# A change to a kernel

A Trainium2 kernel in Tile. Each change is traced through the code before it is run; then its result is given, and at the end why.

## The inputs

From the reference program:

~~~python
D_MODEL = 1024
BATCH = 1
SEQ = 256
DEPTH = 1
ATT_HEADS = 8
ATT_HEAD_DIM = 128
ATT_WIDTH = ATT_HEADS * ATT_HEAD_DIM
MOBA_BLOCK = 256
MOBA_TOPK = 3
Q_CHUNK = 128
ROPE_THETA = 500000.0
ROPE_DIM = ATT_HEAD_DIM // 4
GDN_HEADS = 8
GDN_KDIM = 128
GDN_VDIM = 128
GDN_KWIDTH = GDN_HEADS * GDN_KDIM
GDN_VWIDTH = GDN_HEADS * GDN_VDIM
CONV_WIDTH = 4
GDN_CHUNK = 64
EPS = 1e-6
NEG = -1e30
IN_SPLITS = [ATT_WIDTH, ATT_WIDTH, ATT_WIDTH, ATT_WIDTH,
             GDN_KWIDTH, GDN_KWIDTH, GDN_VWIDTH, GDN_VWIDTH,
             GDN_HEADS, GDN_HEADS,
             D_MODEL, D_MODEL]
IN_COLS = int(sum(IN_SPLITS))
IN_OFFSETS = [int(o) for o in np.cumsum(IN_SPLITS)[:-1]]
PLE_DIM = 256
MLA_HEADS = 8
MLA_NOPE_DIM = 64
MLA_ROPE_DIM = 32
MLA_V_DIM = 64
Q_LORA_RANK = 384
KV_LORA_RANK = 256
SB_HEADS = 8
SB_HEAD_DIM = 64
MLA_WIDTH = MLA_HEADS * MLA_V_DIM
SB_WIDTH = SB_HEADS * SB_HEAD_DIM
MIX_WIDTH = MLA_WIDTH + SB_WIDTH
ROPE_THETA_2 = 10000.0
Q_BLOCK = 128
def setup_inputs(seed=0):
    out = dict(first_inputs(seed))
    for name, value in second_inputs(seed + 1).items():
        if name != "x":
            out[name + "_2"] = value
    return out
def setup_inputs(seed=0):
    import zlib
    import numpy as np
    out = dict(_drawn_inputs(seed))
    spreads = {}
    factors = {'b_router_2': 2.797, 'b_gu_2': 8.0, 'b_dn_2': 8.0, 'g_ple_2': 22.497}
    for name, (base, spread) in spreads.items():
        noise = np.random.default_rng([zlib.crc32(name.encode()), seed]).standard_normal(out[name].shape)
        drawn = base * np.exp(spread * noise) if base else spread * noise
        out[name] = __import__('jax').numpy.asarray(drawn.astype(out[name].dtype))
    for name, factor in factors.items():
        out[name] = (out[name] * factor).astype(out[name].dtype)
    return out
~~~

## The kernel

This version passes the check below. Parts that the changes do not touch are left out, as marked.

~~~python
from contextlib import ExitStack
import concourse.bass as bass
import concourse.tile as tile
from concourse import mybir
from concourse._compat import with_exitstack
F32 = mybir.dt.float32
F32R = mybir.dt.float32r
I32 = mybir.dt.int32
U32 = mybir.dt.uint32
AF = mybir.ActivationFunctionType
ALU = mybir.AluOpType
AX = mybir.AxisListType
P = 128
S = 256
D = 1024
# ... lines 16 to 18 left out
def _consts():
# ... lines 20 to 34 left out
    for s in LEVELS:
        even = np.array([j for j in range(P) if (j // s) % 2 == 0])[None, :]
        lv.append((r // s == even // s + 1))
    cols["levels"] = np.concatenate(lv, 1)
    half = 16
    inv = np.power(np.float32(500000.0), -np.arange(half, dtype=np.float32) * np.float32(2.0 / 32))
# ... lines 41 to 46 left out
    off, at = {}, 0
# ... lines 48 to 54 left out
def tile_net(ctx: ExitStack, tc: tile.TileContext, a: dict, dbg=None):
    nc = tc.nc
    V, A, G, T, SY = nc.vector, nc.scalar, nc.gpsimd, nc.tensor, nc.sync
    dbg = dbg or {}
    cst = ctx.enter_context(tc.tile_pool(name="cst", bufs=1))
    st = ctx.enter_context(tc.tile_pool(name="st", bufs=1))
    sm = ctx.enter_context(tc.tile_pool(name="sm", bufs=4))
    hres = cst.tile([P, 2, D], F32, name="hres")
    xsrc = a["x"][0].rearrange("(t p) d -> p t d", p=P)
    SY.dma_start(hres[:, 0], xsrc[:, 0])
    cuts = [0, _COFF["iota"][0], _COFF["ones"][0], _CARR.shape[1]]
    ctab = [cst.tile([P, cuts[i + 1] - cuts[i]], F32, name=f"C{i}") for i in range(2)]
    SY.dma_start(ctab[0], a["const"][:, :cuts[1]])
    def cc(k):
        o, n = _COFF[k]
# ... lines 70 to 109 stand in the diff
            r_ = raw[i] if i < len(raw) else rows_piece(W, i)
            if i < wide:
                hi, lo = r_ if isinstance(r_, tuple) else piece(None, 4, 512, r_)
                pcs.append([(hi[:, k], lo[:, k]) for k in range(4)])
            else:
                pcs.append([])
                for q in range(2):
                    h_ = w.tile([P, 2, 512], F32R, name="w4")
                    l_ = w.tile([P, 2, 512], F32R, name="w4")
                    split(h_, l_, r_[:, q * 1024:(q + 1) * 1024].rearrange("p (k n) -> p k n", k=2))
                    pcs[-1] += [(h_[:, k], l_[:, k]) for k in range(2)]
        for t in range(2):
            ts = slice(t * P, (t + 1) * P)
            for nh in range(2):
                ps = pp.tile([P, 512], F32, name=name)
                for k in range(8):
                    hi, lo = pcs[2 * nh + k // 4][k % 4]
                    T.matmul(ps, xh[:, k, ts], hi, start=k == 0, stop=False)
                    T.matmul(ps, xh[:, k, ts], lo, start=False, stop=False)
                    T.matmul(ps, xl[:, k, ts], hi, start=False, stop=k == 7)
                evac(t, nh, ps)
    def proj_tok_g(pp, w, xh, xl, nk, n, evac, raw=None):
        ps = [pp.tile([P, 512], F32, name="pm") for _ in range(2)]
        step = min(nk, 2048 // n)
        for k0 in range(0, nk, step):
            kc = min(step, nk - k0)
            hi, lo = piece(w[k0 * P:(k0 + kc) * P], kc, n, raw and raw[k0 // step])
            for t in range(2):
                ts = slice(t * P, (t + 1) * P)
                for k in range(kc):
                    first, last = k0 + k == 0, k0 + k == nk - 1
                    T.matmul(ps[t][:, :n], xh[:, k0 + k, ts], hi[:, k], start=first, stop=False)
                    T.matmul(ps[t][:, :n], xh[:, k0 + k, ts], lo[:, k], start=False, stop=False)
                    T.matmul(ps[t][:, :n], xl[:, k0 + k, ts], hi[:, k], start=False, stop=last)
# ... lines 144 to 147 left out
    def proj_tok_first(pp, w, xh, xl, n, evac, between, raw=(None, None)):
        step = 2048 // n
        pcs = [piece(w[k0 * P:min(k0 + step, 8) * P], min(step, 8 - k0), n, raw[k0 // step]) for k0 in (0, step)]
        for t in range(2):
            ts = slice(t * P, (t + 1) * P)
            ps = pp.tile([P, 512], F32, name="pm")
            for k in range(8):
                hi, lo = (x_[:, k % step] for x_ in pcs[k // step])
                T.matmul(ps[:, :n], xh[:, k, ts], hi, start=k == 0, stop=False)
                T.matmul(ps[:, :n], xh[:, k, ts], lo, start=False, stop=False)
                T.matmul(ps[:, :n], xl[:, k, ts], hi, start=False, stop=k == 7)
# ... lines 159 to 161 left out
    def proj_T_g(pp, w, xh, xl, nk, evac, raw=None):
        ps = [pp.tile([P, 512], F32, name="pm") for _ in range(2)]
        for k0 in range(0, nk, 4):
            hi, lo = piece(w[k0 * P:(k0 + 4) * P], 4, 512, raw and raw[k0 // 4])
            for b in range(2):
                for j in range(2):
                    ns = slice((2 * b + j) * P, (2 * b + j + 1) * P)
                    o = ps[b][:, j * 256:(j + 1) * 256]
                    for k in range(4):
                        first = k0 + k == 0 and j == 0
                        last = k0 + k == nk - 1 and j == 1
                        T.matmul(o, hi[:, k, ns], xh[:, k0 + k], start=first, stop=False)
                        T.matmul(o, hi[:, k, ns], xl[:, k0 + k], start=False, stop=False)
                        T.matmul(o, lo[:, k, ns], xh[:, k0 + k], start=False, stop=last)
# ... lines 176 to 179 left out
    def drain(g):
        for _ in g:
# ... lines 182 to 186 left out
    def together(fill, gens, per=2.5):
        gens = list(gens)
        while True:
            alive = []
            for g in gens:
                for r in g:
                    alive.append(g)
                    break
            gens = alive
            t = 0.0
            while fill is not None and (t < per or not gens):
                r = next(fill, None)
                if r is None:
# ... lines 200 to 202 left out
                else:
                    gens.append(r)
            if fill is None and not gens:
                return
    class Pool:
        def __init__(self, pool, **bufs):
            self.pool, self.bufs = pool, bufs
        def tile(self, shape, dt, name):
            return self.pool.tile(shape, dt, name=name, bufs=self.bufs[name])
    class Pair:
        def __init__(self, w):
            self.t = [w.tile([P, 4, S], F32R, name="w4") for _ in range(2)]
        def __getitem__(self, key):
            _, c, sl = key if len(key) == 3 else (*key, slice(None))
            return self.t[c // 4][:, c % 4, sl]
        def part(self, c0, n, sl=slice(None)):
# ... lines 219 to 226 stand in the diff
        def part(self, c0, n, sl=slice(None)):
            return self.t[:, c0:c0 + n, sl]
    class View:
        def __init__(self, pair, c0):
            self.p, self.c0 = pair, c0
# ... lines 232 to 239 left out
    def transpose(out, in_):
        k = in_.shape[0]
        T.transpose(out, in_, ident[:k, :k])
# ... lines 243 to 246 left out
    def split(hi, lo, src, by=None):
        A.copy(hi, src)
        (by or V).tensor_tensor(lo, src, hi.bitcast(F32), ALU.subtract)
# ... lines 250 to 252 left out
    SY.dma_start(v0, a["pre_norm_w"].rearrange("o (c p) -> (o c) p", p=P))
    SY.dma_start(hres[:, 1], xsrc[:, 1])
# ... lines 255 to 258 left out
    def norm_T(wk, pm, x, gname, xh, xl, tiles=(0, 1)):
        us = {}
        for t in tiles:
            ss = sm.tile([P, 1], F32, name="n_ss")
            u = us[t] = wk.tile([P, D], F32, name="w4")
            A.activation(u, x[:, t], AF.Square, accum_out=ss)
            r = rsqrt(ss, 1, 1.0 / D, EPS, "n_r")
            V.tensor_scalar(u, x[:, t], r[:, :1], None, ALU.mult)
        for t in tiles:
            for b in range(2):
                ps = pm.tile([P, 4, P], F32, name="pm")
# ... lines 270 to 273 left out
                ts = slice(t * P, (t + 1) * P)
                split(xh.part(4 * b, 4, ts), xl.part(4 * b, 4, ts), uT)
    def softmax_T(wk, pm, heads, qT, kT, scale, normalise, res):
# ... lines 277 to 286 left out
                ps = pm.tile([P, per, kn], F32, name="pm")
# ... lines 288 to 301 left out
        PT = []
        dst = [wk.tile([P, 4, P], F32, name="w2") for _ in range(3)]
        for i, (pr, k0) in enumerate(((p0, 0), (p1, 0), (p1, P))):
            ps = pm.tile([P, 4, P], F32, name="pm")
# ... lines 306 to 318 left out
    keep = Pool(ctx.enter_context(tc.tile_pool(name="keep", bufs=1)), w4=4)
    ORDER = "01kstvo"
    cp = ctx.enter_context(ExitStack())
    pp = cp.enter_context(tc.tile_pool(name="pp", bufs=4, space=bass.MemoryType.PSUM))
    with ExitStack() as c1:
        wk = c1.enter_context(tc.tile_pool(name="wk", bufs=1))
        pm = c1.enter_context(tc.tile_pool(name="ps", bufs=4, space=bass.MemoryType.PSUM))
# ... lines 326 to 329 left out
        ps = pm.tile([P, P], F32, name="pm")
        transpose(ps[:, :8], v0)
        V.tensor_copy(vT[:, :8], ps[:, :8])
        xh = Pair(w)
        xl = Pair(w)
        norm_T(w, pm, x, "pre_norm_w", xh, xl)
        ctab.append(wk.tile([P, cuts[3] - cuts[2]], F32, name="C2"))
# ... lines 337 to 340 left out
        rows = [("conv_w", 96), ("gdn_norm_w", 1), ("g_cq_2", 3), ("g_ckv_2", 2),
                ("g_out_mla_2", 4), ("g_out_sb_2", 4), ("g_attn_2", 8), ("g_ple_2", 8)]
        vr = wk.tile([P, P], F32, name="vrow1")
        at = 0
        for n, k in rows:
            voff[n] = 8 + at
            src = a[n]
            src = src.rearrange("o t (c p) -> (o t c) p", p=P) if n == "conv_w" else src.rearrange("o (c p) -> (o c) p", p=P)
            SY.dma_start(vr[at:at + k], src)
            at += k
        ps = pm.tile([P, P], F32, name="pm")
# ... lines 352 to 396 left out
        def decays():
            hi, lo = piece(w_in[:, 8192:8208], 8, 16)
            ps = pp.tile([16, 256], F32, name="pm")
# ... lines 400 to 407 left out
            ps = pm.tile([P, 2, 16], F32, name="pm")
# ... lines 409 to 423 left out
            ps = pm.tile([P, 4, 8], F32, name="pm")
# ... lines 425 to 434 left out
        def conv_half(hh, res):
            for i in range(3):
                cv = w.tile([P, 4, S], F32, name="w4")
                def ev(b, ps, i=i, cv=cv):
# ... lines 439 to 460 left out
            ps = pm.tile([P, 4, P], F32, name="pm")
# ... lines 462 to 466 left out
        def gdn_half(hh, cq, ck, cv):
            hs = slice(hh * 4, hh * 4 + 4)
# ... lines 469 to 509 left out
                    ps = pm.tile([P, 2, 2, P], F32, name="pm")
# ... lines 511 to 526 left out
            for li, s in enumerate(LEVELS):
                ev = [Ts[t].rearrange("p h (b o s) -> p h b o s", o=2, s=s)[:, :, :, 0] for t in range(2)]
                ys, pss = [], []
                for t in range(2):
                    ps = pm.tile([P, 4, 64], F32, name="pm")
# ... lines 532 to 539 left out
                        ps = pm.tile([P, 4, 64], F32, name="pm")
# ... lines 541 to 545 left out
                    ps = pm.tile([P, 4, 64], F32, name="pm")
# ... lines 547 to 595 left out
        def attn_proj(hh, tok):
            for i, nm in enumerate("qkv"):
                z = w.tile([P, 2, 4, P], F32, name="w4")
                def ev(t, ps, z=z, nm=nm):
# ... lines 600 to 607 left out
        def attn_half(hh, tok):
# ... lines 609 to 618 left out
            PT, _ = res[0]
# ... lines 620 to 625 left out
            ps = pm.tile([P, 4, P], F32, name="pm")
# ... lines 627 to 631 left out
        def z_half(base, hh, res):
            sz = w.tile([P, 4, S], F32, name="w4")
            def ev(b, ps):
# ... lines 635 to 639 left out
        def gate_half(br, hh, res):
            gt = w.tile([P, 4, S], F32, name="w4")
            def ev(b, ps):
# ... lines 643 to 670 left out
        for br, (sz, wn) in enumerate(((sza, "w_branch_a"), (szb, "w_branch_b"))):
# ... lines 672 to 675 left out
            for hh in range(2):
                def ev(b, ps, br=br, hh=hh):
# ... lines 678 to 695 left out
        def ev(t, nh, ps):
# ... lines 697 to 709 left out
        xh = Pair(keep)
        xl = Pair(keep)
# ... lines 712 to 739 left out
                ps = pm.tile([P, 4, P], F32, name="pm")
# ... lines 741 to 746 left out
        def lora(g):
            def ev(t, ps):
# ... lines 749 to 763 left out
                    ps = pm.tile([P, 4, P], F32, name="pm")
# ... lines 765 to 772 left out
                ps = pm.tile([P, 4, 64], F32, name="pm")
# ... lines 774 to 781 left out
        def stick(g, qsT, ksT):
# ... lines 783 to 787 left out
            for par in range(2):
                rs = slice(64 * par, 64 * par + 64)
                hs = slice(2 * par, 2 * par + 2)
                z0 = pm.tile([P, 2, S], F32, name="pm")
                z1 = pm.tile([P, 2, P], F32, name="pm")
# ... lines 793 to 798 left out
                for z, sp, ls in ((z0, sp0[:, hs], ls0[:, hs]), (z1, sp1[:, hs], ls1[:, hs])):
# ... lines 800 to 802 left out
                    zz = w.tile([P, 2, S], F32, name="w2")[:, :, :z.shape[2]]
# ... lines 804 to 813 left out
                ps = pm.tile([P, 2, S], F32, name="pm")
# ... lines 815 to 819 left out
            ps = pm.tile([P, 4, P], F32, name="pm")
# ... lines 821 to 827 left out
            for t in range(2):
                ps = pm.tile([P, 4, 64], F32, name="pm")
                for j in range(4):
                    hs = slice((4 * g + j) * 64, (4 * g + j) * 64 + 64)
# ... lines 832 to 837 left out
        wo, pcs, acc, turned, ready, vs = [], [], [], [], [], []
        def out_T(src, t, c0_, gname):
# ... lines 840 to 846 left out
            ps = pm.tile([P, 4, P], F32, name="pm")
# ... lines 848 to 852 left out
            split(mh.part(c0_, 4, ts), ml.part(c0_, 4, ts), uT)
        def out_part(t, nh, hi, lo, c0_):
            ts = slice(t * P, (t + 1) * P)
            mh, ml = turned
            ps = acc[2 * t + nh]
            for k in range(4):
                T.matmul(ps, mh[:, c0_ + k, ts], hi[:, k], start=c0_ + k == 0, stop=False)
                T.matmul(ps, mh[:, c0_ + k, ts], lo[:, k], start=False, stop=False)
                T.matmul(ps, ml[:, c0_ + k, ts], hi[:, k], start=False, stop=c0_ + k == 7)
        def out_first():
            while len(ready) < 2:
                yield 0.0
            turned.extend(Pair(keep) for _ in range(2))
# ... lines 866 to 868 left out
            pcs.extend(piece(None, 4, 512, w_) for w_ in wo[:2])
            acc.extend(pp.tile([P, 512], F32, name="pm") for _ in range(4))
# ... lines 871 to 873 left out
        def fill2():
            proj_tok_first(pp, w_in2[:, 0:384], xh, xl, 384, lambda t, ps: A.copy(cq[:, t], ps),
                           lambda: norm_T(w, pm, hres, "g_attn_2", xh, xl, (1,)))
            yield latent(cq, 384, 0, "g_cq_2")
            yield from proj_tok_g(pp, w_in2[:, 384:672], xh, xl, 8, 288, lambda t, ps: A.copy(ckv[:, t], ps))
# ... lines 879 to 882 left out
            yield from proj_T_g(pp, w_in2[:, 672:1184], xh, xl, 8, lambda b, ps: A.activation(qsT[:, 2 * b:2 * b + 2], ps, AF.Copy, scale=SC))
            for c_ in ORDER:
                if c_ == "0":
                    yield from lora(0)
                    yield mla(0)
                elif c_ == "1":
                    yield from lora(1)
                    yield mla(1)
                elif c_ == "k":
                    yield from proj_T_g(pp, w_in2[:, 1184:1696], xh, xl, 8, lambda b, ps: A.copy(ksT[:, 2 * b:2 * b + 2], ps))
                elif c_ == "v":
                    v_ = w.tile([P, 2, 512], F32, name="w4")
                    yield from proj_tok_g(pp, w_in2[:, 1696:2208], xh, xl, 8, 512, lambda t, ps: A.copy(v_[:, t], ps))
                    vs.append(v_)
                elif c_ == "s":
                    yield stick(0, qsT, ksT)
# ... lines 899 to 904 stand in the diff
        for t in range(2):
# ... lines 906 to 918 stand in the diff
    wdn = a["w_dn_2"].rearrange("o e d f -> (o e d) f")
    EMB = 12
    def pieces(units):
# ... lines 922 to 942 stand in the diff
            if not r:
                r.append(nc.values_load(ap, engines=[mybir.EngineType.SP], min_val=0, max_val=NE - 1) * D)
            return r[0]
        return row
    with ExitStack() as c3:
        kp = c3.enter_context(tc.tile_pool(name="kp", bufs=1))
# ... lines 949 to 962 left out
        bguT = kp.tile([P, NE, 16], F32, name="bguT")
        lgs = [kp.tile([P, NE], F32, name="lg", bufs=2) for _ in range(2)]
        m8 = [kp.tile([P, 8], F32, name="m8", bufs=2) for _ in range(2)]
# ... lines 966 to 969 left out
        def place(i):
            col = lambda x, y: lambda t: (x if i < NS else y)[:, t, i:i + 1]
            bias = lambda: bguT[:, i]
            v = [col(vm_, vp)] + [lambda t: vo[:, t:t + 1]] * (i == DBL)
            return dict(v=v, g=col(gate, gp), bias=lambda: bguT[:, i],
                        row=(lambda: i * D) if i < NS else in_register(eidi[0:1, i:i + 1]))
        def unit(ps_, i):
            return dict(places=ps_, at=i)
        def kind(b):
            return "pair" if len(b["places"]) == 2 else "double" if len(b["places"][0]["v"]) == 2 else "single"
        def rows_of(b):
            return [(v, p["g"]) for p in b["places"] for v in p["v"]]
        with ExitStack() as c4:
            wk = c4.enter_context(tc.tile_pool(name="wk3", bufs=1))
            pm = c4.enter_context(tc.tile_pool(name="pm3", bufs=4, space=bass.MemoryType.PSUM))
            gmo = wk.tile([P, D], F32, name="gmo")
            SY.dma_start(gmo, a["g_moe_2"].broadcast_to([P, D]))
            brt = wk.tile([P, NE], F32, name="brt")
            SY.dma_start(brt, a["b_router_2"].broadcast_to([P, NE]))
            wr = wk.tile([P, 8, NE], F32, name="wr")
            SY.dma_start(wr, a["w_router_2"][0].rearrange("(k p) e -> p k e", p=P))
# ... lines 991 to 999 stand in the diff
                if len(units[-1]["places"]) == 1 and len(units) > 1 and DBL not in (i, i - 1):
                    units[-1]["places"].append(places[i])
# ... lines 1002 to 1008 stand in the diff
            ssq = sm.tile([P, 2, 2], F32, name="po_ss")
            def turn(t, b):
                hs = slice(b * 512, b * 512 + 512)
                V.tensor_tensor(us[t][:, hs], hres[:, t, hs], gmo[:, hs], ALU.mult)
                ps = pm.tile([P, 4, P], F32, name="pm")
                for j in range(4):
                    transpose(ps[:, j], us[t][:, (4 * b + j) * P:(4 * b + j + 1) * P])
                A.copy(uTs[t][:, 4 * b:4 * b + 4], ps)
                sq = wk.tile([P, 512], F32, name="sq")
                A.activation(sq, hres[:, t, hs], AF.Square, accum_out=ssq[:, t, b:b + 1])
                if b:
                    s1 = sm.tile([P, 1], F32, name="po_s1")
                    V.tensor_tensor(s1, ssq[:, t, 0:1], ssq[:, t, 1:2], ALU.add)
                    rr.append(rsqrt(s1, 1, 1.0 / D, EPS, "n_r"))
            def choose(t):
                lg = lgs[t]
                ps = pm.tile([P, NE], F32, name="pm")
# ... lines 1026 to 1029 left out
                f8 = wk.tile([P, 8], F32, name="f8", bufs=2)
                V.max(m8[t], lg)
                V.max_index(i8, m8[t], lg)
                V.tensor_copy(f8, i8)
# ... lines 1034 to 1044 stand in the diff
                for t in range(2):
                    out_part(t, nh, *rest[nh], 4)
                    o = hres[:, t, nh * 512:nh * 512 + 512]
                    V.tensor_tensor(o, o, acc[2 * t + nh], ALU.add)
                    late.append((t, nh))
                    if len(late) > 1:
                        turn(*late.pop(0))
            turn(*late.pop(0))
            if "h2" in dbg:
                SY.dma_start(dbg["h2"].rearrange("(t p) d -> p t d", p=P), hres)
# ... lines 1055 to 1057 left out
            ps = pm.tile([P, 3, NE], F32, name="pm")
# ... lines 1059 to 1066 left out
            for t in range(2):
                ut.append(keep.tile([P, D], F32, name="w4"))
# ... lines 1069 to 1097 left out
        def changes():
# ... lines 1099 to 1111 left out
            x3 = wk.tile([P, NE, 16], F32, name="sw", bufs=4)
            V.tensor_tensor(x3, bguT, bc(o0, 16), ALU.mult)
            e = kp.tile([P, 16], F32, name="e16")
            V.tensor_reduce(e, x3.rearrange("p e c -> p c e"), AX.X, ALU.add)
            V.tensor_tensor(x3, bc(o0, 16), bm(bguT[:, DBL], NE), ALU.mult)
            V.tensor_tensor(bguT, bguT, bc(n0, 16), ALU.mult)
            V.tensor_tensor(bguT, bguT, x3, ALU.add)
            V.tensor_copy(bguT[:, DBL], e)
# ... lines 1120 to 1138 left out
        wk = c3.enter_context(tc.tile_pool(name="wk4", bufs=1))
        ph = c3.enter_context(tc.tile_pool(name="ph", bufs=4, space=bass.MemoryType.PSUM))
        pm = c3.enter_context(tc.tile_pool(name="pm4", bufs=4, space=bass.MemoryType.PSUM))
        def mm(*x_, **y_):
            return tc.keep_in_program_order(T.matmul(*x_, **y_))
        def turn_(out, in_):
            k = in_.shape[0]
            return tc.keep_in_program_order(T.transpose(out, in_, ident[:k, :k]))
        def gather(b):
            vs = [v for v, _ in rows_of(b)]
            nb = len(vs)
            dd = wk.tile([P, 2, 2, 64], F32, name="dd", bufs=2)
            for t in range(2):
                for i in range(nb):
                    V.tensor_scalar(dd[:, t, i], iota, vs[i](t), None, ALU.is_equal)
            b["xs"] = wk.tile([P, 8, P], F32, name="xs", bufs=2)
            n = nb * 64
            yield
# ... lines 1157 to 1163 stand in the diff
                yield
        def scatter_rows(b):
            dg = wk.tile([P, 2, 2, 64], F32, name="dg", bufs=1)
            rs = rows_of(b)
# ... lines 1168 to 1172 left out
            ps = pm.tile([P, 2, P], F32, name="pm")
            for t in range(2):
                turn_(ps[:, t], dg[:, t].rearrange("p a s -> p (a s)"))
# ... lines 1176 to 1180 left out
        def activation(b, z):
            kd = kind(b)
            n = 1 if kd == "single" else 2
            m = 8 // n
            if z < n:
                gl = []
# ... lines 1187 to 1194 stand in the diff
                            turn_(ps[:, c_], h)
                    gl.append(ps)
                for i in range(2):
                    ps = gl[i]
                    g = gl[i] = wk.tile([P, m, 64 * n], F32, name="sw", bufs=4)
                    cs = slice(i * 8 + z * m, i * 8 + z * m + m)
                    if kd == "pair":
                        bi = bguT[:, b["at"]:b["at"] + 2, cs].rearrange("p e c -> p c e")
                        bi = bi[:, :, :, None].broadcast_to([P, m, 2, 64])
                        V.tensor_tensor(g.rearrange("p c (e s) -> p c e s", e=2), ps.rearrange("p c (e s) -> p c e s", e=2), bi, ALU.add)
                    else:
                        V.tensor_tensor(g, ps, bc(b["places"][0]["bias"]()[:, cs], 64 * n), ALU.add)
# ... lines 1207 to 1215 left out
                b["act"].append(act)
                yield
        def gated(b, yp, room):
            b["y"] = yh, yl = [wk.tile([P, D], F32R, name=nm, bufs=nb) for nm, nb in (room or (("yh", 1), ("yl", 1)))]
            for n_ in range(2):
                ns = slice(n_ * 512, n_ * 512 + 512)
                A.activation(yh[:, ns], yp[n_], AF.Copy, scale=b["gs"])
                V.scalar_tensor_tensor(yl[:, ns], yp[n_], b["gs"], yh[:, ns].bitcast(F32), ALU.mult, ALU.subtract)
        def combine(b, tiles=(0, 1)):
            for t in tiles:
                pss = [pm.tile([P, 512], F32, name="pm") for _ in range(2)]
                for nh in range(2):
                    ns = slice(nh * 512, nh * 512 + 512)
                    for i, y in enumerate(b["y"]):
                        mm(pss[nh], b["oh"][:, t], y[:, ns], start=i == 0, stop=i == 1)
                for nh in range(2):
                    o = hres[:, t, nh * 512:nh * 512 + 512]
# ... lines 1233 to 1260 stand in the diff
                    sl = slice(j * 512, j * 512 + 512)
                    if kd == "double":
                        mm(o, x(None, chunk), ws[0][:, z, sl], start=chunk == 0, stop=chunk == nchunks - 1)
                        continue
                    for i in range(2):
                        if kd == "pair":
# ... lines 1267 to 1274 stand in the diff
            def start(g):
                next(g, None)
                todo.append(g)
# ... lines 1278 to 1281 left out
            def after(i):
                todo.extend(f(nxt) for f in more.get(i, ()))
# ... lines 1284 to 1287 left out
            for i in range(n + 1):
                if i < n:
                    b = units[i]
                    kd = kind(b)
# ... lines 1292 to 1303 stand in the diff
                        (V.tensor_copy if j // 2 else A.copy)(b["hs"][j // 2][:, j % 2 * 512:j % 2 * 512 + 512], hp[j])
                    for u_ in units[i + 2:i + 3] if i else units[1:3]:
                        start(gather(u_))
                    sc = scatter_rows(b)
                    next(sc)
                    todo += [activation(b, 0), sc, activation(b, 1)]
                if i:
                    b = units[i - 1]
                    kd = kind(b)
                    act = b["act"]
                    m = 8 // len(act)
                    half = lambda t_, c_: t_[:, c_ % m]
# ... lines 1316 to 1325 stand in the diff
                        done.append(b)
                    else:
                        todo.append(combine(b))
# ... lines 1329 to 1332 left out
        def load_biases(nxt):
            bdn.extend(wk.tile([P, 512], F32, name="bdn", bufs=2) for _ in range(2))
# ... lines 1335 to 1337 left out
        def biases(nxt):
            gT = wk.tile([P, 2, P], F32, name="gT")
            ps = pm.tile([P, 2, P], F32, name="pm")
            for t in range(2):
                turn_(ps[:NE, t], gate[:, t])
            V.tensor_copy(gT[:NE], ps[:NE])
            yield
            for nh in range(2):
                for t in range(2):
                    ns = slice(nh * 512, nh * 512 + 512)
                    ps = pm.tile([P, 512], F32, name="pm")
                    mm(ps, gT[:NE, t], bdn[nh][:NE], start=True, stop=True)
                    V.tensor_tensor(hres[:, t, ns], hres[:, t, ns], ps, ALU.add)
                    yield
        bdn, nov = [], []
        def blocks(nxt):
# ... lines 1354 to 1362 stand in the diff
                    cur = wk.tile([P, 2, 2], F32, name="cur")
                    oh = wk.tile([P, NE], F32, name="oh")
                    x1 = wk.tile([P, NE], F32, name="x1")
                    bs = wk.tile([P, 2], F32, name="bs")
                    jf = wk.tile([P, 1], F32, name="jf")
                    V.tensor_copy(jf, iota16[:, bass.ds(jv, 1)])
# ... lines 1369 to 1384 left out
                    ej = nc.values_load(ji[0:1, 1:2], engines=[mybir.EngineType.SP], min_val=0, max_val=NE - 1)
                    bi = bias_of(ej)
                    one = [unit([dict(row=lambda: ej * D, v=[lambda t: cur[:, 0, t:t + 1]],
# ... lines 1388 to 1395 stand in the diff
            nc.gpsimd.dma_start(emb[0], a["p_2"][0, 0].rearrange("(t p) d -> p t d", p=P))
            yield
        def embed(nxt):
            pt = emb[0]
            w_ = nxt()
# ... lines 1401 to 1407 stand in the diff
            pv.extend(keep.tile([P, D], F32, name="w4") for _ in range(2))
            for t in range(2):
                for nh in range(2):
                    ps = pm.tile([P, 512], F32, name="pm")
                    for k in range(2):
                        mm(ps, pT[:, k, t * P:(t + 1) * P], w_[:, k, nh * 512:nh * 512 + 512], start=k == 0, stop=k == 1)
                    A.copy(pv[t][:, nh * 512:nh * 512 + 512], ps)
                    yield
        first = [lambda nxt, g=g: g() for g in (chosen, gates, changes, overflow)]
        last = run(units, order, ready, {-1: first, 2: [load_biases], 3: [biases], 4: [blocks], 6: [load_embed], EMB - 1: [embed]})
# ... lines 1418 to 1432 stand in the diff
            s1 = sm.tile([P, 1], F32, name="po_s1")
            V.tensor_tensor(s1, ssq[:, t, 0:1], ssq[:, t, 1:2], ALU.add)
            return rsqrt(s1, 1, 1.0 / D, EPS, "n_r")
        for t in range(2):
            ts = slice(t * P, (t + 1) * P)
            drain(combine(last, (t,)))
            for b in range(2):
                ps = pm.tile([P, 4, P], F32, name="pm")
                for j in range(4):
                    transpose(ps[:, j], hres[:, t, (4 * b + j) * P:(4 * b + j + 1) * P])
                uT = wk.tile([P, 4, P], F32, name="sw", bufs=4)
                V.tensor_tensor(uT, ps, bc(vecs("g_ple_2", 4 * b, 4), P), ALU.mult)
                split(xh.part(4 * b, 4, ts), xl.part(4 * b, 4, ts), uT)
            for b in range(2):
                sg = wk.tile([P, 512], F32, name="sw", bufs=4)
# ... lines 1448 to 1454 stand in the diff
            ns = slice(nh * 512, nh * 512 + 512)
            o = hres[:, t, ns]
            sg = wk.tile([P, 512], F32, name="sw", bufs=4)
# ... lines 1458 to 1461 left out
            og[nh] = wk.tile([P, D], F32, name="hs", bufs=2)[:, :512]
# ... lines 1463 to 1466 left out
            for b in range(2):
# ... lines 1468 to 1472 left out
                SY.dma_start(a["out"][0, t * P:(t + 1) * P, b * 512:b * 512 + 512], o)
        proj_rows(ph, None, None, xh, xl, ev, gate_w, 4, "ph")
_INS = ["x", "pre_norm_w", "w_in", "conv_w", "a_log", "dt_bias", "gdn_norm_w", "w_branch_a", "w_branch_b", "w_out",
        "post_norm_w", "p_2", "positions_2", "w_in_2", "g_attn_2", "g_cq_2", "w_uq_2", "g_ckv_2", "w_ukv_2",
        "g_out_mla_2", "g_out_sb_2", "w_o_2", "g_moe_2", "w_router_2", "b_router_2", "w_gu_2", "b_gu_2", "w_dn_2",
        "b_dn_2", "g_ple_2", "w_ple_gate_2", "w_ple_proj_2", "g_final_2"]
def kernel(**inputs):
# ... lines 1480 to 1486 stand in the diff
        arrays[f"in_{name}_dram"] = v
        aps[name] = nc.dram_tensor(f"in_{name}_dram", v.shape, mybir.dt.from_np(v.dtype), kind="ExternalInput").ap()
    aps["out"] = nc.dram_tensor("out_0_dram", (1, S, D), F32, kind="ExternalOutput").ap()
# ... lines 1490 to 1493 left out
~~~

## The check

Each version is built for the chip and then run in the instruction-level simulator with its race detector on. The run must end, and the outputs must be finite and agree with the reference within bounds. A version can fail by a data race, a semaphore race, a deadlock, NaN or inf, wrong values, a read of memory that it has not written, or a refusal by the build. The simulator fills memory that was never written with NaN and refuses most reads of bytes that still belong to an earlier tile. Tile gives a tile its slot at its first write; tiles of one tag take their slots in the order in which the code first writes them, while other ready work may be reordered; a deadlock over slots is found when the kernel is built.

## Change 1, to the kernel above

~~~diff
--- before.py
+++ after.py
@@ -70,40 +70,29 @@
         i = max(i for i in range(3) if cuts[i] <= o)
         return ctab[i][:, o - cuts[i]:o - cuts[i] + n]
     ident = cc("ident")
-    RAW, HL = 3, 2
-    raws = [(st, "raw", RAW)]
-    parts = [(st, HL)]
-    count = [0, 0]
-    def slots():
-        return sum(n_ for _, _, n_ in raws)
-    def load(src, kc, n, pool=None, rows="(k p) n -> p k n"):
-        if pool is None:
-            i = count[0] % slots()
-            count[0] += 1
-            for pool, name, nb in raws:
-                if i < nb:
-                    break
-                i -= nb
-        else:
-            (pool, nb), name = pool, "raw"
-        raw = pool.tile([P, 2048], F32, name=name, bufs=nb)
-        SY.dma_start(raw[:, :kc * n].rearrange("p (k n) -> p k n", k=kc), src.rearrange(rows, p=P))
+    RAW, HL = 2, 2
+    half = [None]
+    def load(src, kc, n, raw=None):
+        if raw is None:
+            if half[0] is None:
+                t = st.tile([P, 2, 2048], F32, name="raw", bufs=RAW)
+                raw, half[0] = t[:, 0], t[:, 1]
+            else:
+                raw, half[0] = half[0], None
+        SY.dma_start(raw[:, :kc * n].rearrange("p (k n) -> p k n", k=kc), src.rearrange("(k p) n -> p k n", p=P))
         return raw
-    def piece(src, kc, n, raw=None, by=None):
+    def piece(src, kc, n, raw=None, room=None):
         if raw is None:
             raw = load(src, kc, n)
-        i = count[1] % sum(n_ for _, n_ in parts)
-        count[1] += 1
-        pool, nb = parts[0] if i < parts[0][1] else parts[1]
-        hi = pool.tile([P, 2048], F32R, name="whi", bufs=nb)
-        lo = pool.tile([P, 2048], F32R, name="wlo", bufs=nb)
+        pool, name, nb = room or (st, "hl", HL)
+        t = pool.tile([P, 2, 2048], F32R, name=name, bufs=nb)
         m = kc * n
-        split(hi[:, :m], lo[:, :m], raw[:, :m], by)
-        v = lambda t: t[:, :m].rearrange("p (k n) -> p k n", k=kc)
-        return v(hi), v(lo)
-    def rows_piece(W, i, pool=None):
+        split(t[:, 0, :m], t[:, 1, :m], raw[:, :m])
+        v = lambda t_: t_[:, :m].rearrange("p (k n) -> p k n", k=kc)
+        return v(t[:, 0]), v(t[:, 1])
+    def rows_piece(W, i, raw=None):
         nh, k0 = i // 2, (i % 2) * 4
-        return load(W[k0 * P:(k0 + 4) * P, nh * 512:(nh + 1) * 512], 4, 512, pool)
+        return load(W[k0 * P:(k0 + 4) * P, nh * 512:(nh + 1) * 512], 4, 512, raw)
     def proj_rows(pp, w, W, xh, xl, evac, raw=(), wide=2, name="pm"):
         pcs = []
         for i in range(4):
@@ -219,8 +208,7 @@
             assert c0 // 4 == (c0 + n - 1) // 4
             return self.t[c0 // 4][:, c0 % 4:c0 % 4 + n, sl]
     class Room:
-        def __init__(self):
-            t = st.tile([P, 2048], F32R, name="raw", bufs=RAW)
+        def __init__(self, t):
             self.t = t.rearrange("p (c s) -> p c s", c=8)
         def __getitem__(self, key):
             return self.t[key]
@@ -899,6 +887,7 @@
                 elif c_ == "t":
                     yield stick(1, qsT, ksT)
                 else:
+                    half[0] = None
                     wo.extend(rows_piece(a["w_o_2"][0], i) for i in (0, 2, 1, 3))
                     yield out_first()
         together(fill2(), [])
@@ -906,13 +895,16 @@
             out_T(osb, t, 4, "g_out_sb_2")
         for t in range(2):
             out_part(t, 1, *pcs[1], 0)
-        count[1] = 0
         rest = [piece(None, 4, 512, wo[2])]
-        count[0] = 0
     RAW2 = 4
     raw2 = ctx.enter_context(tc.tile_pool(name="raw2", bufs=1))
-    raws += [(raw2, "raw", RAW2), (raw2, "whi", 2), (raw2, "wlo", 2), (st, "whi", HL), (st, "wlo", HL)]
-    parts.append((raw2, 2))
+    early, later = (st, "raw", RAW), (raw2, "raw", RAW2)
+    rooms = [early] + [later] * RAW2 + [early] + [(st, "hl", HL)] * HL
+    count = [0]
+    def room(dt=F32):
+        pool, name, nb = rooms[count[0] % len(rooms)]
+        count[0] += 1
+        return pool.tile([P, 4096], dt, name=name, bufs=nb)
     NE = 32
     NJ = 15
     wgu = a["w_gu_2"].rearrange("o e d f -> (o e d) f")
@@ -922,21 +914,26 @@
         for i in range(len(units) + 1):
             if i < len(units):
                 rs = [p["row"]() for p in units[i]["places"]]
-                for k in range(8):
+                for k in range(4):
                     for r in rs:
-                        yield wgu[bass.ds(r + k * P, P)], 1, 2 * D, "(k p) n -> p k n"
+                        yield wgu[bass.ds(r + k * 2 * P, 2 * P)], 2, 2 * D
             if i:
                 rs = [p["row"]() for p in units[i - 1]["places"]]
-                for q in range(4):
+                for q in range(2):
                     for r in rs:
-                        yield wdn[bass.ds(r + q * 2 * P, 2 * P)], 2, D, "(p k) n -> p k n"
+                        yield wdn[bass.ds(r + q * 4 * P, 4 * P)], 4, D
             if i == EMB:
-                yield a["w_ple_proj_2"][0], 2, D, "(k p) n -> p k n"
-    def ahead_or_none(order):
-        for src, kc, m, rows in order:
-            return load(src, kc, m, None, rows), kc, m
-    def ahead(order, n, pool=None):
-        return [(load(src, kc, m, pool, rows), kc, m) for src, kc, m, rows in (next(order) for _ in range(n))]
+                yield a["w_ple_proj_2"][0], 2, D
+    def ahead(order, n):
+        r = []
+        for src, kc, m in order:
+            raw = room()
+            v = raw[:, :kc * m].rearrange("p (k n) -> p k n", k=kc)
+            SY.dma_start(v, src.rearrange("(p k) n -> p k n", p=P))
+            r.append(v)
+            if len(r) == n:
+                break
+        return r
     def in_register(ap):
         r = []
         def row():
@@ -991,9 +988,8 @@
             sums = wk.tile([P, 2, P], F32, name="sums")
             SY.dma_start(sums, a["const"][:, cuts[2]:cuts[2] + 2 * P].rearrange("p (a b) -> p a b", a=2))
             ones, ustr = sums[:, 0], sums[:, 1]
-            brs = [wk.tile([P, 2 * P], F32, name="br", bufs=2) for _ in range(2)]
-            for g in range(2):
-                SY.dma_start(brs[g], a["b_gu_2"][0].rearrange("e (q f) -> (e q) f", f=2 * P)[g * P:(g + 1) * P])
+            brs = wk.tile([P, 4 * P], F32, name="br")
+            SY.dma_start(brs, a["b_gu_2"][0].rearrange("e (q f) -> (e q) f", f=4 * P))
             places = [place(i) for i in range(NE)]
             units = [unit(places[:1], 0)]
             for i in range(1, NE):
@@ -1002,7 +998,7 @@
                 else:
                     units.append(unit([places[i]], i))
             order = pieces(units)
-            ready = ahead(order, RAW + RAW2 + 4)
+            ready = ahead(order, len(rooms))
             rr, ut = [], []
             us = [wk.tile([P, D], F32, name="u", bufs=2) for _ in range(2)]
             uTs = [wk.tile([P, 8, P], F32, name="uT", bufs=2) for _ in range(2)]
@@ -1034,11 +1030,10 @@
                 V.tensor_scalar(sel[:, t], iota32, f8[:, 0:1], None, ALU.is_equal)
                 for k in range(1, 4):
                     V.scalar_tensor_tensor(sel[:, t], iota32, f8[:, k:k + 1], sel[:, t], ALU.is_equal, ALU.add)
-            for g in range(2):
-                ps = pm.tile([P, 2, P], F32, name="pm")
-                for k in range(2):
-                    transpose(ps[:, k], brs[g][:, k::2])
-                A.copy(bguT[:, g * 16:(g + 1) * 16].rearrange("p e (q k) -> p k (e q)", k=2), ps)
+            ps = pm.tile([P, 4, P], F32, name="pm")
+            for k in range(4):
+                transpose(ps[:, k], brs[:, k::4])
+            A.copy(bguT.rearrange("p e (q k) -> p k (e q)", k=4), ps)
             late = []
             rest.append(piece(None, 4, 512, wo[3]))
             for nh in range(2):
@@ -1157,7 +1152,8 @@
             for z in range(2):
                 ps = pm.tile([P, 4, P], F32, name="pm")
                 for c_ in range(4):
-                    ds_ = slice((4 * z + c_) * P, (4 * z + c_ + 1) * P)
+                    k, j = divmod(4 * z + c_, 2)
+                    ds_ = slice(k * 2 * P + j, (k + 1) * 2 * P, 2)
                     for t in range(2):
                         mm(ps[:, c_, :n], ut[t][:, ds_], dd[:, t, :nb], start=t == 0, stop=t == 1)
                 A.copy(b["xs"][:, 4 * z:4 * z + 4, :n], ps[:, :, :n])
@@ -1187,8 +1183,8 @@
                 for i in range(2):
                     ps = pm.tile([P, m, 64 * n], F32, name="pm")
                     for c_ in range(m):
-                        q, k = (z * m + c_) // 2, c_ % 2
-                        h = b["hs"][i][:, q * 2 * P + k:(q + 1) * 2 * P:2]
+                        q, k = divmod(z * m + c_, 4)
+                        h = b["hs"][i][:, q * 4 * P + k:(q + 1) * 4 * P:4]
                         if n == 1:
                             mm(ps[:, c_], h, cc("fold"), start=True, stop=True)
                         else:
@@ -1233,28 +1229,25 @@
                     V.tensor_tensor(o, o, pss[nh], ALU.add)
                 yield
         def bias_of(ev):
-            br = wk.tile([P, 512], F32, name="sw", bufs=4)[:8, :2 * P]
-            SY.dma_start(br, a["b_gu_2"][0].rearrange("e (q f) -> e q f", f=2 * P)[bass.ds(ev, 1)].rearrange("o q f -> (o q) f"))
-            ps = pm.tile([P, 2, 8], F32, name="pm")
-            for k in range(2):
-                turn_(ps[:, k], br[:, k::2])
+            br = wk.tile([P, 512], F32, name="sw", bufs=4)[:4]
+            SY.dma_start(br, a["b_gu_2"][0].rearrange("e (q f) -> e q f", f=4 * P)[bass.ds(ev, 1)].rearrange("o q f -> (o q) f"))
+            ps = pm.tile([P, 4, 4], F32, name="pm")
+            for k in range(4):
+                turn_(ps[:, k], br[:, k::4])
             bi = wk.tile([P, 16], F32, name="bie")
-            V.tensor_copy(bi.rearrange("p (q k) -> p k q", k=2), ps)
+            V.tensor_copy(bi.rearrange("p (q k) -> p k q", k=4), ps)
             return bi
         def run(units, order, ready, more=None, room=None):
             more = more or {}
             n = len(units)
             def refill():
-                while len(ready) < slots() - 1:
-                    r = ahead_or_none(order)
-                    if r is None:
-                        return
-                    ready.append(r)
+                n = len(rooms) - len(ready)
+                if n > 0:
+                    ready.extend(ahead(order, n))
             def nxt():
                 if not ready:
                     ready.extend(ahead(order, 1))
-                raw, kc, m = ready.pop(0)
-                return raw[:, :kc * m].rearrange("p (k n) -> p k n", k=kc)
+                return ready.pop(0)
             def products(kd, outs, chunk, x, ws, z, nchunks, js=(0, 1)):
                 for j in js:
                     o = outs[j]
@@ -1267,8 +1260,7 @@
                             c_, w_, zz = chunk, ws[i], z
                             first, last = c_ == 0, c_ == nchunks - 1
                         else:
-                            c_ = chunk + i
-                            w_, zz = (ws[i], z) if len(ws) == 2 else (ws[0], z + i)
+                            c_, w_, zz = chunk + i, ws[0], z + i
                             first, last = c_ < 2, c_ >= nchunks - 2
                         mm(o[64 * i:64 * i + 64], x(i, c_), w_[:, zz, sl], start=first, stop=last)
             todo = []
@@ -1292,12 +1284,12 @@
                     xs = b["xs"]
                     x = lambda h, c_: xs[:, c_] if h is None else xs[:, c_, 64 * h:64 * h + 64] if kd == "pair" else xs[:, c_, :64]
                     hp = [ph.tile([P, 512], F32, name="ph") for _ in range(4)]
-                    k = 0
-                    while k < 8:
-                        ws = [nxt() for _ in range(1 if kd == "double" else 2)]
-                        products(kd, hp, k, x, ws, 0, 8, range(4))
+                    step = 2 if kd == "single" else 1
+                    for k in range(4):
+                        ws = [nxt() for _ in b["places"]]
+                        for z in range(0, 2, step):
+                            products(kd, hp, 2 * k + z, x, ws, z, 8, range(4))
                         refill()
-                        k += 2 if kd == "single" else 1
                     b["act"] = []
                     b["hs"] = [wk.tile([P, D], F32, name="hs", bufs=2) for _ in range(2)]
                     for j in (0, 2, 1, 3):
@@ -1316,10 +1308,11 @@
                     x = lambda h, c_: (half(act[c_ // m], c_) if h is None else
                                        half(act[c_ // m], c_)[:, 64 * h:64 * h + 64] if kd == "pair" else half(act[c_ // m], c_))
                     yp = [pm.tile([P, 512], F32, name="pm") for _ in range(2)]
-                    for q in range(4):
+                    step = 2 if kd == "single" else 1
+                    for q in range(2):
                         ws = [nxt() for _ in b["places"]]
-                        for z in range(0, 2, 2 if kd == "single" else 1):
-                            products(kd, yp, 2 * q + z, x, ws, z, 8)
+                        for z in range(0, 4, step):
+                            products(kd, yp, 4 * q + z, x, ws, z, 8)
                         refill()
                     gated(b, yp, room)
                     if i == n:
@@ -1354,9 +1347,8 @@
             nov.append(nc.values_load(novi[0:1, 0:1], min_val=0, max_val=NJ))
             yield
         def further():
-            every = raws[:]
-            raws[:] = raws[:1]
-            count[0] = 0
+            every = rooms[:]
+            rooms[:] = [early] * RAW
             with tc.If(nov[0] > 0):
                 with tc.For_i(0, nov[0]) as jv:
                     ji = wk.tile([P, 2], I32, name="ji")
@@ -1388,8 +1380,7 @@
                                       g=lambda t: cur[:, 1, t:t + 1], bias=lambda: bi)], 0)]
                     for _ in combine(run(one, pieces(one), [], None, (("hs", 2), ("hs", 2)))):
                         pass
-            raws[:] = every
-        big = raw2, RAW2
+            rooms[:] = every
         pv, emb = [], []
         def load_embed(nxt):
             emb.append(wk.tile([P, 2, 256], F32, name="bdn", bufs=2))
@@ -1401,7 +1392,7 @@
             ps = pm.tile([P, 2, 2, P], F32, name="pm")
             for t in range(2):
                 for k in range(2):
-                    turn_(ps[:, k, t], pt[:, t, k * P:(k + 1) * P])
+                    turn_(ps[:, k, t], pt[:, t, k::2])
             pT = wk.tile([P, 2, S], F32, name="sw", bufs=4)
             V.tensor_copy(pT, ps.rearrange("p k t q -> p k (t q)"))
             yield
@@ -1418,15 +1409,16 @@
         if "h3" in dbg:
             SY.dma_start(dbg["h3"].rearrange("(t p) d -> p t d", p=P), hres)
             return
-        count[1] = 0
-        gate_w = [rows_piece(a["w_ple_gate_2"][0], i, big) for i in range(4)]
+        gate_w = []
+        for i in range(2):
+            t = raw2.tile([P, 2, 2048], F32, name="raw", bufs=RAW2)
+            gate_w += [rows_piece(a["w_ple_gate_2"][0], 2 * i + j, t[:, j]) for j in range(2)]
         gate_w[0] = piece(None, 4, 512, gate_w[0])
         further()
-        count[1] = 1
         gf = wk.tile([P, D], F32, name="xs", bufs=2)
         SY.dma_start(gf, a["g_final_2"][None, :].broadcast_to([P, D]))
-        xh = Room()
-        xl = Room()
+        t = st.tile([P, 2, 2048], F32R, name="raw", bufs=RAW)
+        xh, xl = Room(t[:, 0]), Room(t[:, 1])
         ssq = sm.tile([P, 2, 2], F32, name="po_ss")
         rr = []
         def total(t):
@@ -1448,7 +1440,7 @@
                 A.activation(sg, hres[:, t, b * 512:b * 512 + 512], AF.Square, accum_out=ssq[:, t, b:b + 1])
             rr.append(total(t))
             for i in ((1, 2), (3,))[t]:
-                gate_w[i] = piece(None, 4, 512, gate_w[i])
+                gate_w[i] = piece(None, 4, 512, gate_w[i], later if i > 1 else None)
         ssq = sm.tile([P, 2, 2], F32, name="po_ss")
         og = {}
         def ev(t, nh, ps):
@@ -1480,7 +1472,7 @@
     import numpy as np
     import concourse.bacc as bacc
     from concourse.bass_utils import run_bass_kernel_spmd
-    nc = bacc.Bacc("TRN2", target_bir_lowering=False, num_devices=1)
+    nc = bacc.Bacc("TRN2", target_bir_lowering=False, num_devices=1, dynamic_dma_scratch_size=4096)
     arrays, aps = {}, {}
     for name in _INS + ["const"]:
         v = np.ascontiguousarray(_CARR if name == "const" else inputs[name])
~~~

### Trace

1. The hunks, in order.
 - Loader: `raw` in `st` becomes 2 tiles of [P,2,2048], handed out as halves. `whi`/`wlo` become one tag `hl`, [P,2,2048], 2 slots.
 - `Room` takes a half tile.
 - Branch "o": `half[0] = None` before the four `w_o_2` loads.
 - Tail of c1: the `count` resets go. `rooms` lists `early`, four `later`, `early`, then two `(st, "hl", HL)`.
 - `pieces`/`ahead`: 4096-float pieces, rows read as `(p k)`.
 - `brs` becomes one [P,512] tile, and `ready = ahead(order, len(rooms))`.
 - `bguT`, gather, activation, `bias_of` and the embed transpose get new strides.
 - `run`: new loops and refill. `further`: `rooms` cut to two `early`.
 - Tail: gate weights, `Room`s, `piece(..., later ...)`. The builder gets `dynamic_dma_scratch_size=4096`.

2. Gate/up permutation. A piece takes rows `r + k*2P` to `+2P` as `(p k)`, so partition p, sub-row j holds row 256k+2p+j. Gather uses `slice(k * 2 * P + j, (k + 1) * 2 * P, 2)` with k, j = divmod(4z+c_, 2). Chunk 0 gives columns 0,2,..,254; chunk 3 gives 257,..,511; chunk 7 gives 769,..,1023. Each has 128 columns and matches. For "single", chunk 2k+i uses `ws[0]`, sub-row i; start holds for c_ 0 and 1, stop for 6 and 7, on separate 64-row halves. These agree.

3. Down permutation. A piece holds row 512q+4p+k; the activation reads `q * 4 * P + k:(q + 1) * 4 * P:4` with divmod by 4. Chunk 5 is q=1, k=1: columns 513,517,..,1021. `products(kd, yp, 4 * q + z, ...)` runs chunks 0..7 with z the same k. Bias: `brs` row (e,q) holds 512 columns; `brs[:, k::4]` transposed gives b[e, 512q+4p+k], stored at c = 4q+k, which is the column that `cs` selects. The four transposes fill [P,4,P], 2 KiB, one bank. `bias_of` has 4 rows and [P,4,4], the same mapping. Embed: rows 2p+k of the projection against `pt[:, t, k::2]`. All consistent.

4. Space. `st` was 3x8 + 4x8 = 56 KiB, now 2x16 + 2x16 = 64. `raw2` was 4x8 + 4x8 = 64, now 4x16 = 64. `br` is 2 KiB both ways. Growth is 8 KiB, while the scratch argument goes down to 4096; the Trainium skill describes a 16 KiB per-partition descriptor carveout by default, so 12 KiB comes back if this argument sizes it. The total cannot be formed from the printed lines. The printed gpsimd DMA has 256 rows of 1 KiB, a small descriptor load.

5. Does the half-tile loader hold slots too long in the first phase? Load 2i needs both halves of tile i-2, that is loads up to 2i-3, consumed: distance three, the same as with RAW=3 single tiles. The odd load uses a tile already placed. Before the `w_o_2` loads `half` is cleared, so the loads for indices 0 and 2 share tile X and those for 1 and 3 share tile Y. The prior users of both slots were consumed by earlier code. No cycle there.

6. Who holds `hl` when `ahead` runs? `pcs.extend(piece(None, 4, 512, w_) for w_ in wo[:2])` writes hl tiles H0 and H1. `rest = [piece(None, 4, 512, wo[2])]` writes H2. H0 is used up by the omitted `out_part` calls on the first half, H1 by `out_part(t, 1, *pcs[1], 0)`. H2 is used later, by `out_part(t, nh, *rest[nh], 4)` at nh=0. So H2 takes H0's slot and the slot of H1 is the next free.

7. `ready = ahead(order, len(rooms))` has n = 1+4+1+2 = 8, and each trip allocates and issues its DMA at once:
 - trip 0: `early`, slot of X (freed by the `pcs` splits);
 - trips 1 to 4: `raw2`, fresh;
 - trip 5: `early`, slot of Y, which `wo[3]` still occupies;
 - trips 6 and 7: `hl` tiles H3 and H4.
 Then, further down the code, `rest.append(piece(None, 4, 512, wo[3]))` writes H5, also in `(st, "hl", HL)` since `room` is None.

8. Can H5 get a slot? Tiles of a tag are first written in code order: H3, H4, H5, with two slots. H3 goes into H1's slot. H4 needs H2 released, which the nh=0 `out_part` calls do. H5 needs H3 released. H3 is piece 6 of `order`: unit 0 gives pieces 0 to 3 (one place, k=0..3), so piece 6 belongs to unit 1's gate/up rows. Its only readers are the `products` matmuls of unit 1 inside `run`.

9. Does unit 1 depend on H5? Its matmuls need `xs`, gathered from `ut`, with the selections that `choose` makes from the routed rows. Those come from `turn`, which reads `hres` after `V.tensor_tensor(o, o, acc[2 * t + nh], ALU.add)`; for nh=1 that follows `out_part(t, 1, *rest[1], 4)`, which reads H5. So H5 waits for H3's release, and H3's release waits for H5's contents.

10. A second loop, shorter: trip 5 waits for Y, released only after the `wo[3]` split, and that split writes H5. Trip 6's DMA comes after trip 5 on the same SY stream, and H5 waits behind H3, the tile of trip 6.

11. Did the old version do this? It asked for RAW+RAW2+4 = 11 loads out of 15 slots: three `st` raw, four `raw2` raw, four in `raw2` `whi`/`wlo`. The `st` `whi`/`wlo` entries came last and were not reached before `rest[1]`, which, with `count[1]` at 1, went to `st`. The new count of 8 reaches them, so the constant does not carry over.

12. Remaining places. `further` has rooms of two `early` tiles and `ahead(order, 1)` refills in order. `xh`, `xl` share one raw tile; `piece(..., later)` uses `raw2` after its pieces are consumed. Nothing there is met before step 9.

13. The strides and shapes agree. The look-ahead claims both `hl` slots before the last `w_o_2` piece is written, and its release depends on that piece. This holds on every schedule that keeps the tag's order, so the build should report a slot deadlock.

Verdict before the run: it deadlocks (chance of passing: 9 in 100).

### Result

The version deadlocked.

~~~text
DeadlockException: Deadlock detected!
Tile raw_5434 (needed by I-5435, InstDMACopy from kernel.py::932) is waiting for a slot of tag 'raw' (without tag= or offset=, a tile's tag is its name) of pool 'st' (bufs=2); all of that tag's slots are held by raw_5169, raw_5424.
Tile hl_5451 (needed by I-5452, InstTensorCopy from kernel.py::236) is waiting for a slot of tag 'hl' (without tag= or offset=, a tile's tag is its name) of pool 'st' (bufs=2); all of that tag's slots are held by hl_5436, hl_5438.
Tile raw_5740 (needed by I-5741, InstDMACopy from kernel.py::932) is waiting for a slot of tag 'raw' (without tag= or offset=, a tile's tag is its name) of pool 'raw2' (bufs=4); all of that tag's slots are held by raw_5426, raw_5428, raw_5430, raw_5432.
If the tiles on a line above must be live at the same time, raise bufs= for their tag or give some of them another tag.
  line 1482, in kernel: with tile.TileContext(nc) as tc:
~~~

## Trying a fix

Steps 7 to 9 found it: `hl_5451`, the split of `wo[3]`, waits on look-ahead tiles `hl_5436` and `hl_5438`. Step 10 explains `raw_5434`, held out by `raw_5169`. `raw_5740` waits behind four unread `raw2` pieces. The first look-ahead must omit the two `hl` rooms.

~~~diff
--- before.py
+++ after.py
@@ -999,5 +999,5 @@
                     units.append(unit([places[i]], i))
             order = pieces(units)
-            ready = ahead(order, len(rooms))
+            ready = ahead(order, len(rooms) - HL)
             rr, ut = [], []
             us = [wk.tile([P, D], F32, name="u", bufs=2) for _ in range(2)]
~~~

Six loads end at the second `early` room, so the `wo[3]` split takes an `hl` slot from already readable pieces and then frees `raw_5169`. The first `refill` in `run` finds five pieces ready and takes rooms 6, 7 and 0, after both `rest` pieces and piece 0 have been read in code order. No tile is added. The risks are a hidden fault in the embed or tail, the smaller DMA scratch and the space total. Chance of passing: 80 in 100.

The patched version passed the check.

The pass confirms that six first loads end the deadlock, and that the scratch size, the space and the new strides satisfy the check. It does not measure any margin, and the patched version was not run on a chip. The patch cures the fault. It moves the request for the two `hl` pieces from the first look-ahead to the first `refill` in `run`, and the later refills still use all eight rooms. The printed code also shows another place to mend, which was not run: the split of `wo[3]` could be written ahead of the first look-ahead.

## Why change 1 failed

The deciding rule is Tile's, stated with the check: a tag's tiles take slots at first write, in code order. A load written earlier therefore claims its slot ahead of a later `piece`, whichever is needed sooner. Before the change the first request was a constant that ended short of the `st` entries for `whi` and `wlo`; `len(rooms)` reaches every entry.

On a chip. The build stops while the instructions are being ordered, so no program exists and nothing reaches a chip.

The trace in hindsight. Steps 7 to 9 found the cause. The return path through `hres` is read from the code, and steps 6 and 9 partly rest on omitted lines.

Step 10's second loop is false: H5 does wait behind H3, but the loop also needs trip 6 to wait for trip 5 on the SY stream. The message shows trips 6 and 7 holding both `hl` slots while trip 5's tile has none; trip 5 is held up by the cycle. The patched version keeps its wait on the `wo[3]` split but has no loop.

Step 7's "allocates and issues its DMA at once" is false for trip 5. Step 12's "`ahead(order, 1)` refills" holds for `nxt` only; `refill` asks for `len(rooms) - len(ready)`.

The pass settles the space doubt of step 4 for the build.

To carry over. When a prefetch list draws on a tag that other code still uses, count how many entries of that tag the first request reaches. If a tile of that tag written later in the code feeds the readers that would release the prefetched ones, check that it still gets a slot without waiting for those readers.
